# A change to a kernel

A Trainium2 kernel in raw Bass. Each change is traced through the code before it is run; then its result is given, and at the end why.

## The inputs

From the reference program:

~~~python
D_MODEL = 1024
BATCH = 1
SEQ = 256
DEPTH = 2
EPS = 1e-6
HEAD_DIM = 64
Q_BLOCK = 128
LRU_WIDTH = 512
LRU_BLOCKS = 8
LRU_BLOCK = LRU_WIDTH // LRU_BLOCKS
CONV_WIDTH = 4
LRU_C = 8.0
NSA_HEADS = 8
NSA_KV_GROUPS = 2
NSA_HPG = NSA_HEADS // NSA_KV_GROUPS
CMP_LEN = 32
CMP_STRIDE = 16
CMP_HIDDEN = 128
SLC_LEN = 64
SLC_TOPN = 8
WIN = 512
FORCE_SCORE = 1e4
DSA_HEADS = 16
DSA_KV_HEADS = 2
DSA_HPG = DSA_HEADS // DSA_KV_HEADS
IDX_HEADS = 8
IDX_DIM = 64
IDX_TOPK_MAX = 256
D_FF = -(-8 * D_MODEL // (3 * 256)) * 256
NSA_Q = NSA_HEADS * HEAD_DIM
NSA_KV = NSA_KV_GROUPS * HEAD_DIM
IN0_SIZES = (LRU_WIDTH, LRU_WIDTH, NSA_Q, NSA_KV, NSA_KV, NSA_KV, NSA_KV, NSA_KV, NSA_KV, NSA_HEADS * 3)
IN0 = sum(IN0_SIZES)
MIX0 = LRU_WIDTH + NSA_Q
IN1_SIZES = (DSA_HEADS * HEAD_DIM, DSA_KV_HEADS * HEAD_DIM, DSA_KV_HEADS * HEAD_DIM, IDX_HEADS * IDX_DIM, IDX_DIM, IDX_HEADS)
IN1 = sum(IN1_SIZES)
MIX1 = DSA_HEADS * HEAD_DIM
CTX_LEN = 256
GRID_W = 64
SGU_HEADS = 4
def setup_inputs(seed=0):
    out = dict(first_inputs(seed))
    for name, value in second_inputs(seed + 1).items():
        if name != "x":
            out[name + "_2"] = value
    return out
def setup_inputs(seed=0):
    import zlib
    import numpy as np
    out = dict(_drawn_inputs(seed))
    spreads = {}
    factors = {'l0_norm_mix': 3.662,
     'l0_norm_ffn': 3.116,
     'l0_mod_b': 3.351,
     'l0_conv_b': 5.316,
     'l0_lru_ba': 8.0,
     'l0_lru_bx': 8.0,
     'l0_cmp_pe_k': 6.521,
     'l0_cmp_w1_k': 2.673,
     'l1_norm_mix': 3.104,
     'l1_norm_ffn': 3.239,
     'l1_mod_b': 3.961,
     'ctx_2': 3.563,
     'b_ada_2': 4.067,
     'sgu_norm_2': 8.0,
     'b_sgu_2': 8.0,
     'q_lora_norm_2': 8.0,
     'kv_lora_norm_2': 8.0,
     'q_norm_2': 8.0,
     'k_norm_2': 8.0}
    for name, (base, spread) in spreads.items():
        noise = np.random.default_rng([zlib.crc32(name.encode()), seed]).standard_normal(out[name].shape)
        drawn = base * np.exp(spread * noise) if base else spread * noise
        out[name] = __import__('jax').numpy.asarray(drawn.astype(out[name].dtype))
    for name, factor in factors.items():
        out[name] = (out[name] * factor).astype(out[name].dtype)
    return out
~~~

## The kernel

This version passes the check below. Parts that the changes do not touch are left out, as marked.

~~~python
from contextlib import ExitStack
import numpy as np
import concourse.bass as bass
from concourse import mybir
F32 = mybir.dt.float32
ACT = mybir.ActivationFunctionType
ALU = mybir.AluOpType
X = mybir.AxisListType.X
P = 128
D = 1024
DC = D // P
T = 256
NT = T // P
F = 2816
FC = F // P
EPS = 1e-6
HD = 64
TAKEN = -3e38
NEG = -1e30
FLOOR = -1e20
# ... lines 21 to 29 left out
MH, NOPE, ROPE = 4, 128, 64
QKD = NOPE + ROPE
# ... lines 32 to 35 left out
C_CAUSAL = C_CMP + NT * 256
C_IDENT = C_CAUSAL + P
# ... lines 38 to 69 left out
def ada(matrix, first=0, end=12):
# ... lines 71 to 88 left out
    for layer in range(2):
        for stream in ("ctx", "x"):
# ... lines 91 to 98 left out
def program(nc, A):
    ctx = ExitStack()
    with ctx:
        def sb(name, cols):
            return ctx.enter_context(nc.sbuf_tensor(name, [P, cols], F32))
        def sem(name):
            return ctx.enter_context(nc.semaphore(name))
        ring = sb("ring", SLOTS * SLOT)
        xT_ = sb("xT", DC * T)
        cT_ = sb("ctxT", DC * T)
# ... lines 109 to 114 stand in the diff
        csil_ = sb("csil", DC * 32)
        small = sb("small", 200)
        brow = sb("brow", 1024)
        SCR = 19456
        scr = sb("scr", SCR)
        banks = [ctx.enter_context(nc.psum_tensor(f"bank{i}", [P, 512], F32)) for i in range(8)]
        def v3(t, o, a, b):
            return t[:, o:o + a * b].rearrange("p (a b) -> p a b", a=a)
        csil, wrt = v3(csil_, 0, DC, 32), csil_
        xT, cT, hT = v3(xT_, 0, DC, T), v3(cT_, 0, DC, T), v3(hT_, 0, DC, T)
        causal = tab[:, 0:P]
        ident = tab[:, C_IDENT - C_CAUSAL:C_IDENT - C_CAUSAL + P]
# ... lines 127 to 137 left out
        def vec(name, c=0, n=1):
            return vecs[:, vcol[name] + c:vcol[name] + c + n]
        MODO = [0, 48, 96, 192]
# ... lines 141 to 170 left out
        pe_to_dve, dve_read = sem("pe_to_dve"), sem("dve_read")
        pe_to_act, act_read = sem("pe_to_act"), sem("act_read")
        pe_phase, act_phase, dve_phase = sem("pe_phase"), sem("act_phase"), sem("dve_phase")
        dve_chain, act_chain = sem("dve_chain"), sem("act_chain")
        dve_made_for_pe, act_made_for_pe = sem("dve_made_for_pe"), sem("act_made_for_pe")
        dve_made_for_act, act_made_for_dve = sem("dve_made_for_act"), sem("act_made_for_dve")
# ... lines 177 to 184 left out
        scores_ready, negmax_ready, exp_done = sem("scores_ready"), sem("negmax_ready"), sem("exp_done")
# ... lines 186 to 192 left out
            def take(self, *shape):
                n = 1
                for s in shape:
                    n *= s
                ap = scr[:, self.at:self.at + n]
                self.at += n
                assert self.at <= SCR, self.at
                if len(shape) == 2:
                    ap = ap.rearrange("p (a b) -> p a b", a=shape[0])
                elif len(shape) == 3:
                    ap = ap.rearrange("p (a b c) -> p a b c", a=shape[0], b=shape[1])
                return ap
# ... lines 205 to 253 left out
        a2 = Arena(2304)
        kTn = a2.take(MH, 2 * T)
        kTr = a2.take(2, 2 * T)
        vv = a2.take(4, 512)
        uT = a2.take(2, T)
        vg = a2.take(NT, 256)
        fq = a2.take(NT, 256)
        cqT = a2.take(3, T)
        lsq = a2.take(4, T)
# ... lines 263 to 271 stand in the diff
        qsq = pt2.rearrange("p h (c t) -> p h c t", c=2)
        qrsq = a2.take(2, T)
        ra = a2.take(2, T)
        rb = a2.take(2, T)
        qTn = a2.take(MH, T)
        qTr = a2.take(2, T)
        wsT = a2.take(512)
        sgu_gain = brow[:, 0:256]
# ... lines 280 to 301 left out
        def source(key):
# ... lines 303 to 325 left out
            if kind == "out":
                layer, half = key[1:]
# ... lines 328 to 362 left out
        def _(sp):
# ... lines 364 to 389 left out
            def load_rows(layer):
                sp.dma_start(sgu_gain, A["sgu_norm_2"][layer:layer + 1, :].to_broadcast([P, 256]))\
                    .then_inc(row_loads, 16)
                for h in range(MH):
                    lo = h % 2 * HD
                    sp.dma_start(sgu_bias[lo:lo + HD, h // 2, :],
                                 A["b_sgu_2"][layer, h:h + 1, :].to_broadcast([HD, P])).then_inc(row_loads, 16)
            k = 0
            while k < len(pieces):
                key = pieces[k]
                if key[0] == "moe":
                    layer, per = key[1], 12
                    with sp.Fori(0, NG) as g:
                        for m in range(per):
                            _, _, kind, _, s = pieces[k + m]
                            sp.wait_ge(slots_released, g * per + (k + m - SLOTS + 1))
                            for j in range(GE):
                                dst = slot(k + m)[:, j * 1024:(j + 1) * 1024]
                                if kind < 2:
                                    dst = dst.rearrange("p (s n) -> p s n", s=2)
                                sp.dma_start(dst, moe_source(layer, kind, g, s, j)).then_inc(
# ... lines 411 to 415 left out
                for (p0, p1), (o, n), src in source(key):
                    dst = slot(k)[p0:p1, o:o + n]
                    if len(src.shape) == 3:
                        dst = dst.rearrange("p (a b) -> p a b", a=src.shape[1])
                    sp.dma_start(dst, src).then_inc(slot_loaded[k % SLOTS], 16)
# ... lines 421 to 444 left out
        def _(pe):
# ... lines 446 to 449 left out
            def mm(out, lhsT, rhs, start=True, stop=True, signal=None):
                ins = nc.tensor.matmul(out, lhsT, rhs, start=start, stop=stop, skip_group_check=True)
                if signal is not None:
                    ins.then_inc(signal, 1)
                elif owed:
                    owed.pop(0)
                    ins.then_inc(slots_released, 1)
                return ins
            def turn(out, in_, signal=None):
                k = in_.shape[0]
                ins = nc.tensor.transpose(out, in_, ident[0:k, 0:k])
                if signal is not None:
                    ins.then_inc(signal, 1)
                return ins
            def barrier():
                n["phase"] += 1
                pe.drain().then_inc(pe_phase, 1)
                pe.wait_ge(act_phase, n["phase"])
                pe.wait_ge(dve_phase, n["phase"])
            def from_dve():
                n["from_dve"] += 1
                pe.wait_ge(dve_made_for_pe, n["from_dve"])
# ... lines 472 to 474 left out
            def bank_for_dve():
                k = n["dve"]
                n["dve"] += 1
                if k >= 2:
                    pe.wait_ge(dve_read, k - 1)
                return banks[k % 2]
# ... lines 481 to 569 left out
            def ffn(layer, extra):
                keys = ffn_pieces(layer, extra)
# ... lines 572 to 614 left out
            def attention(N, S, V, n_blocks, pt_, pr_, fill=()):
                u0 = n["unit"]
                for i in range(N + 3):
                    if i < N:
                        u = u0 + i
                        if u >= 2:
                            pe.wait_ge(exp_done, u - 1)
                        S(i, banks[4 + u % 2])
                    if 2 <= i < N + 2:
                        u = u0 + i - 2
                        pe.wait_ge(probs_ready, u + 1)
                        if u >= 2:
                            pe.wait_ge(turned_copied, u - 1)
                        nb = n_blocks(i - 2)
                        for b in range(nb):
                            turn(banks[6 + u % 2][:, b * P:(b + 1) * P],
                                 pr_[:, u % 2, b * P:(b + 1) * P], turned if b == nb - 1 else None)
                    if i >= 3:
                        u = u0 + i - 3
                        pe.wait_ge(turned_copied, u + 1)
                        V(i - 3, pt_[:, u % 2, :])
                    if fill and i % 2 == 1 and i // 2 < len(fill):
                        ada_pieces([fill[i // 2]], i // 2 == len(fill) - 1)
                n["unit"] += N
# ... lines 639 to 748 left out
            def S(i, b):
                qt, c, g = units[i]
                nk, lo = (qt + 1) * P, g * HD
# ... lines 752 to 822 left out
            def S1(i, b):
                qt, cp, g = units1[i]
                nk, lo = (qt + 1) * P, g * HD
# ... lines 826 to 852 left out
            def mixers(layer, stream):
                full_ = stream == 1 or layer == 0
# ... lines 855 to 902 left out
                for t in range(NT):
                    b = bank_for_act()
                    mm(b[:, :], cqT[:, 2, t * P:(t + 1) * P], wukv[:, :, 1, :], signal=pe_to_act)
                if full_:
                    for h in range(MH):
                        for c in range(2):
                            mm(banks[4 + h % 2][:, h // 2 * T:(h // 2 + 1) * T],
                               wuq[:, c, h * QKD:h * QKD + NOPE], cqT[:, c, :], start=(c == 0),
                               stop=(c == 1), signal=pe_made_for_act if c and h == MH - 1 else None)
                    b = bank_for_act()
                    for h in range(MH):
                        lo = h % 2 * HD
                        for c in range(2):
                            mm(b[lo:lo + HD, h // 2 * T:(h // 2 + 1) * T],
# ... lines 917 to 932 stand in the diff
                from_act()
                head_sums(qsq, lambda c: qrsq[:, c, :])
                tb = use(("tab",))
                dftn = tb[:, C_DFTN:C_DFTN + 1024].rearrange("p (t s n) -> p t s n", t=NT, s=2)
                dftd = tb[:, C_DFTD:C_DFTD + 256].rearrange("p (s n) -> p s n", s=2)
                for c in range(2):
                    b = bank_for_dve()
                    for s in range(2):
                        for t in range(NT):
                            mm(b[:, s * T:(s + 1) * T], fq[:, t, c * P:(c + 1) * P], dftn[:, t, s, :],
# ... lines 943 to 948 stand in the diff
                            h = 2 * c + g
                            mm(b[g * HD:(g + 1) * HD, c * T + t * P:c * T + (t + 1) * P],
# ... lines 951 to 957 stand in the diff
                for c in range(2):
                    b = bank_for_dve()
                    for s in range(2):
                        mm(b[:, 0:T], dftd[:, s, :], acs[:, s, c, :], start=(s == 0), stop=(s == 1),
                           signal=pe_to_dve if s else None)
                nk = 2 * T if stream else T
                units2 = mla_units()
                def S2(i, b):
                    qt, h = units2[i]
                    c, lo = h // 2, h % 2 * HD
                    mm(b[:, 0:nk], qTn[:, h, qt * P:(qt + 1) * P], kTn[:, h, 0:nk], start=True, stop=False)
                    mm(b[:, 0:nk], qTr[lo:lo + HD, c, qt * P:(qt + 1) * P], kTr[lo:lo + HD, c, 0:nk],
                       start=False, stop=True, signal=scores_ready)
                def V2(i, ptu):
# ... lines 972 to 1024 left out
            def experts(layer, streams):
# ... lines 1026 to 1032 left out
                with pe.Fori(0, NG) as g:
# ... lines 1034 to 1053 left out
                    pe.drain().then_inc(gu_done, 1)
# ... lines 1055 to 1076 left out
                    pe.drain().then_inc(y_ready, 1)
# ... lines 1078 to 1097 left out
        def _(act):
            n = {"act": 0, "phase": 0, "ln": 0, "chain": 0, "gu": 0, "unit": 0, "from_dve": 0,
                 "x": 0, "xn": 0, "ada": 0, "from_pe": 0}
            def barrier():
                n["phase"] += 1
                act.drain().then_inc(act_phase, 1)
                act.wait_ge(pe_phase, n["phase"])
                act.wait_ge(dve_phase, n["phase"])
            def link(ins):
                n["chain"] += 1
                ins.then_inc(act_chain, 1)
                act.wait_ge(act_chain, n["chain"])
            def job():
                k = n["act"]
                n["act"] += 1
                act.wait_ge(pe_to_act, k + 1)
                return banks[2 + k % 2]
            def from_dve():
                n["from_dve"] += 1
                act.wait_ge(dve_made_for_act, n["from_dve"])
            def norm(src, dst, xn_, B, std_, sq, chunks=True, scale=None):
                k = n["ln"]
                n["ln"] += 1
                for c in range(DC):
# ... lines 1122 to 1124 left out
                    nc.scalar.activation(sq[:, c, :], src[:, c, :], ACT.Square).then_inc(squares_ready, 1)
                act.wait_ge(var_ready, k + 1)
                nc.scalar.activation(std_, std_, ACT.Sqrt).then_inc(std_ready, 1)
                for c in range(DC if B else 0):
                    n["xn"] += 1
                    act.wait_ge(xn_ready, n["xn"])
                    nc.scalar.activation(dst[:, c, :], xn_[:, c, :], ACT.Identity, bias=B(c),
                                         scale=scale(c) if scale else 1.0).then_inc(h_ready, 1)
            def ada_pieces(count):
                for _ in range(count):
# ... lines 1135 to 1139 left out
                    nc.scalar.copy(brow[:, (k % 2) * 512:(k % 2 + 1) * 512], banks[2][:, :])\
                        .then_inc(ada_copied, 1)
            def ffn(extra):
                at = ada_after(extra)
                for f in range(FC):
                    k = n["gu"]
                    n["gu"] += 1
                    act.wait_ge(gu_ready, k + 1)
                    if f >= 2:
                        act.wait_ge(act_ready, k - 1)
                    nc.scalar.activation(sil[:, k % 2, :], banks[k % 2][:, 0:T], ACT.Silu)\
                        .then_inc(silu_ready, 1)
# ... lines 1152 to 1157 stand in the diff
                        nb = nb_of(i - 2)
                        act.wait_ge(turned, u + 1)
                        nc.scalar.copy(pt_[:, u % 2, 0:nb * P], banks[6 + u % 2][:, 0:nb * P])\
                            .then_inc(turned_copied, 1)
                    if i < N:
                        u = u0 + i
                        nb = nb_of(i)
                        nk = nb * P // segs
                        act.wait_ge(negmax_ready, u + 1)
# ... lines 1167 to 1179 stand in the diff
            ins.then_inc(act_made_for_pe, 1)
            link(nc.scalar.activation(lam[:, 0:4], vec("l0_lru_lambda", 0, 4), ACT.Abs))
            link(nc.scalar.activation(lam[:, 4:8], lam[:, 0:4], ACT.Exp, scale=-1.0))
            nc.scalar.activation(lam[:, 8:12], lam[:, 4:8], ACT.Ln, bias=1.0).then_inc(act_made_for_dve, 1)
            ada_pieces(len(ADA_AT["start"]))
            from_dve()
            norm(xT, hT, xn, lambda c: mod(0, 0, c), std, hT, False)
            for m in range(LC):
                b = job()
                nc.scalar.activation(gg[:, m, :], b[:, 0:T], ACT.Gelu_apprx_tanh).then_inc(act_read, 1)
            for m in range(4):
                b = job()
                nc.scalar.copy(q0[:, m, :], b[:, 0:T]).then_inc(act_read, 1)
            b = job()
            nc.scalar.copy(ks0, b[:, 0:T]).then_inc(act_read, 1)
            b = job()
            nc.scalar.copy(vs0, b[:, 0:T].rearrange("p (a b) -> p a b", a=2)).then_inc(act_read, 1)
            b = job()
            nc.scalar.copy(kw0, b[:, 0:T]).then_inc(act_read, 1)
            b = job()
            nc.scalar.copy(vw0, b[:, 0:T].rearrange("p (a b) -> p a b", a=2)).then_inc(act_read, 1)
            b = job()
            nc.scalar.activation(gts.rearrange("p t h k -> p (t h k)"), b[:, 0:48], ACT.Sigmoid)\
                .then_inc(act_read, 1)
            for m in range(LC):
                b = job()
                nc.scalar.activation(rr[:, m, :], b[:, 0:T], ACT.Sigmoid, bias=vec("l0_lru_ba", m))
                nc.scalar.activation(ii[:, m, :], b[:, T:2 * T], ACT.Sigmoid, bias=vec("l0_lru_bx", m))\
                    .then_inc(act_read, 1)
            act.wait_ge(act_read, n["act"])
# ... lines 1210 to 1212 left out
            ins.then_inc(act_made_for_dve, 1)
# ... lines 1214 to 1217 left out
            ins.then_inc(act_read, 1)
            act.drain().then_inc(act_made_for_pe, 1)
            from_dve()
            nc.scalar.activation(th, th, ACT.Sqrt).then_inc(act_made_for_dve, 1)
            for t in range(NT):
                from_dve()
                nc.scalar.activation(pc[:, t], pc[:, t], ACT.Exp, scale=HD ** -0.5).then_inc(act_made_for_dve, 1)
# ... lines 1225 to 1232 left out
            for m in range(1, 8, 2):
                b = job()
                nc.scalar.copy(q1[:, m, :], b[:, 0:T]).then_inc(act_read, 1)
            b = job()
            nc.scalar.copy(k1, b[:, 0:T]).then_inc(act_read, 1)
            for m in (1, 3):
                b = job()
                nc.scalar.copy(qi[:, m, :], b[:, 0:T]).then_inc(act_read, 1)
            barrier()
            for t in range(NT):
                for m in range(4):
# ... lines 1244 to 1247 left out
                    nc.scalar.activation(rel[:, k % 2, :], b[:, :], ACT.Relu, scale=HD ** -0.5)\
                        .then_inc(act_read, 1)
                    act.drain().then_inc(act_made_for_dve, 1)
# ... lines 1251 to 1256 left out
            def mixers(layer, stream):
                full_ = stream == 1 or layer == 0
# ... lines 1259 to 1270 left out
                act.drain().then_inc(act_made_for_pe, 1)
                from_dve()
                nc.scalar.activation(lrs, lrs, ACT.Sqrt).then_inc(act_made_for_dve, 1)
                ms = small[:, 112:114]
                if full_:
                    b = job()
                    nc.scalar.activation(uT, b[:, :].rearrange("p (c t) -> p c t", c=2),
                                         ACT.Gelu_apprx_tanh).then_inc(act_read, 1)
                    b = job()
                    nc.scalar.activation(vg, b[:, :].rearrange("p (c t) -> p c t", c=2),
                                         ACT.Gelu_apprx_tanh).then_inc(act_read, 1)
                    act.wait_ge(act_read, n["act"])
                    for t in range(NT):
                        nc.scalar.activation(qsq[:, 0, t, :], vg[:, t, :], ACT.Square,
                                             accum_out=ms[:, t:t + 1])
# ... lines 1286 to 1293 stand in the diff
                    nc.scalar.copy(vv[:, 2 * stream + t, :], b[:, :]).then_inc(act_read, 1)
# ... lines 1295 to 1306 stand in the diff
                    nc.scalar.activation(ms, ms, ACT.Sqrt)
                nc.scalar.activation(rk, rk, ACT.Sqrt)
# ... lines 1309 to 1318 stand in the diff
                from_dve()
                norm(src, mhT, mxn, lambda c: mod(2 + layer, 3, c, 1, cond), mstd, mhT, False,
                     lambda c: ac(8, c))
                for t in range(NT):
                    for half in range(2):
                        b = job()
                        nc.scalar.copy(xtok[:, t, half * 512:(half + 1) * 512], b[:, :]).then_inc(act_read, 1)
                act.drain().then_inc(act_made_for_pe, 1)
                from_dve()
                nc.scalar.activation(small[:, 128:128 + NT * NE], small[:, 128:128 + NT * NE], ACT.Exp)\
                    .then_inc(act_made_for_dve, 1)
                for c in range(1, DC, 2):
                    b = job()
                    nc.scalar.activation(xsT[stream][:, c, :], b[:, :], ACT.Identity, scale=ac(8, c),
                                         bias=mod(2 + layer, 3, c, 1, cond)).then_inc(act_read, 1)
# ... lines 1334 to 1361 left out
        def _(dve):
            n = {"dve": 0, "phase": 0, "ln": 0, "chain": 0, "gu": 0, "unit": 0, "from_act": 0, "acc": 0,
                 "ada": 0, "index": 0, "from_pe": 0}
            def barrier():
                n["phase"] += 1
                dve.drain().then_inc(dve_phase, 1)
                dve.wait_ge(pe_phase, n["phase"])
                dve.wait_ge(act_phase, n["phase"])
            def link(ins):
                n["chain"] += 1
                ins.then_inc(dve_chain, 1)
                dve.wait_ge(dve_chain, n["chain"])
            def job():
                k = n["dve"]
                n["dve"] += 1
                dve.wait_ge(pe_to_dve, k + 1)
                return banks[k % 2]
            def from_act():
                n["from_act"] += 1
                dve.wait_ge(act_made_for_dve, n["from_act"])
            tt, ts_, stt = nc.vector.tensor_tensor, nc.vector.tensor_scalar, nc.vector.scalar_tensor_tensor
            def bc(ap, axis, shape):
                return ap.unsqueeze(axis).to_broadcast(shape)
            def norm(src, dst, xn_, std_, A_=None):
# ... lines 1386 to 1388 left out
                ts_(std_, b[:, 0:T], 1.0 / D, EPS, ALU.mult, ALU.add).then_inc(var_ready, 1)
                dve.wait_ge(std_ready, k + 1)
                nc.vector.reciprocal(std_, std_).then_inc(dve_read, 1)
                dve.wait_ge(dve_read, n["dve"])
# ... lines 1393 to 1408 left out
            def ada_pieces(keys):
                for _, matrix, s in keys:
                    n["ada"] += 1
                    dve.wait_ge(ada_cols, n["ada"])
                    if matrix < 2:
                        src, dst = banks[3][:, 0:4], mods[:, MODO[matrix] + 4 * s:MODO[matrix] + 4 * s + 4]
                        bias = vec(f"l{matrix}_mod_b", 4 * s, 4)
                    else:
                        src = banks[3][:, 0:8].rearrange("p (a b) -> p a b", b=2)
                        o = MODO[matrix] + 8 * s
                        dst = mods[:, o:o + 8].rearrange("p (a b) -> p a b", b=2)
                        bias = bc(vec("b_ada_2", (matrix - 2) * 48 + 4 * s, 4), 2, [P, 4, 2])
                    tt(dst, src, bias, ALU.add).then_inc(ada_read, 1)
# ... lines 1422 to 1443 left out
            def attention(N, segs, pr_, scale, nb_of, sums, negs, gate, V, every, fill=()):
                u0 = n["unit"]
                rs = small[:, 94:98]
                for i in range(N + 3):
                    if i < N:
                        u = u0 + i
                        nk = nb_of(i) * P // segs
                        dve.wait_ge(scores_ready, u + 1)
                        ng = negs[:, (u % 2) * 2:(u % 2) * 2 + segs]
# ... lines 1453 to 1459 stand in the diff
                        dve.wait_ge(exp_done, u + 1)
                        sm = sums[:, (u % 2) * 2:(u % 2) * 2 + segs]
                        r = rs[:, (u % 2) * 2:(u % 2) * 2 + segs]
                        link(ts_(r, sm, 1e-30, None, ALU.max))
                        link(nc.vector.reciprocal(r, r))
                        if gate is not None:
                            link(tt(r, r, gate(i - 1), ALU.mult))
                        for s in range(segs):
                            p_ = pr_[:, u % 2, s * nk:(s + 1) * nk]
                            ins = ts_(p_, p_, r[:, s:s + 1], None, ALU.mult)
                        ins.then_inc(probs_ready, 1)
                    if i >= 3 and (i - 3) % every == every - 1:
                        b = job()
                        V(i - 3, b)
                    if fill and i % 2 == 1 and 1 <= i // 2 < len(fill):
                        ada_pieces([fill[i // 2 - 1]])
                        if i // 2 == len(fill) - 1:
# ... lines 1477 to 1482 stand in the diff
            nc.vector.tensor_reduce(selector[:, 0:3], ident.rearrange("p (j i) -> p i j", j=4)[:, 0:3, :],
                                    X, ALU.add)
            b = job()
            for t in range(3):
                rows = third_rows if t == 2 else sum(VEC_ROWS[m] for m in VEC_NAMES[t])
                nc.vector.tensor_copy(vecs[:, t * P:t * P + rows], b[:, t * P:t * P + rows])
            nc.vector.tensor_copy(peT, b[:, 384:448]).then_inc(dve_read, 1)
            dve.drain().then_inc(dve_made_for_act, 1)
            for dst in (xT, cT):
                for c in range(0, DC, 2):
                    b = job()
                    nc.vector.tensor_copy(dst[:, c:c + 2, :], b[:, :].rearrange("p (a b) -> p a b", a=2))\
                        .then_inc(dve_read, 1)
# ... lines 1496 to 1513 left out
            dve.drain().then_inc(dve_made_for_act, 1)
            norm(xT, hT, xn, std, lambda c: ac(0, c))
            link(nc.vector.memset(axp[:, :, 0:3], 0.0))
            for m in range(LC):
                b = job()
                nc.vector.tensor_copy(axp[:, m, 3:], b[:, 0:T]).then_inc(dve_read, 1)
                dve.wait_ge(dve_read, n["dve"])
# ... lines 1521 to 1527 left out
                ins.then_inc(dve_made_for_pe, 1)
            for kv in range(2):
# ... lines 1530 to 1538 left out
                ins.then_inc(dve_read, 1)
                dve.drain().then_inc(dve_made_for_pe, 1)
            from_act()
            link(tt(rr, aa, aa, ALU.mult))
            stt(th, rr, 1.0, th, ALU.add, ALU.mult).then_inc(dve_made_for_act, 1)
# ... lines 1544 to 1548 left out
            ins.then_inc(dve_read, 1)
            dve.drain().then_inc(dve_made_for_pe, 1)
# ... lines 1551 to 1553 left out
            dve.drain().then_inc(dve_chain, 1)
            n["chain"] += 1
            dve.wait_ge(dve_chain, n["chain"])
# ... lines 1557 to 1563 left out
            for t in range(NT):
                for g in range(2):
# ... lines 1566 to 1570 left out
                    tt(pc[:, t, 4 * g:4 * g + 4, :], s3, bc(mg, 2, [P, 4, 32]), ALU.subtract)\
                        .then_inc(dve_read, 1)
                dve.drain().then_inc(dve_made_for_act, 1)
# ... lines 1574 to 1578 left out
                tt(pc[:, t], pc[:, t], bc(sm8, 2, [P, 8, 32]), ALU.mult).then_inc(dve_made_for_pe, 1)
            for t in range(NT):
                b = job()
                nc.vector.tensor_copy(pcT[:, :, t * P:(t + 1) * P],
                                      b[:, 0:256].rearrange("p (a b) -> p a b", a=2)).then_inc(dve_read, 1)
            dve.drain().then_inc(dve_made_for_pe, 1)
            units = nsa_units()
            def V0(i, b):
                qt, c, g = units[i]
                nc.vector.tensor_copy(yT[:, 4 + c, qt * P:(qt + 1) * P], b[:, 0:P]).then_inc(dve_read, 1)
# ... lines 1589 to 1603 left out
            for m in range(0, 8, 2):
                b = job()
                nc.vector.tensor_copy(q1[:, m, :], b[:, 0:T]).then_inc(dve_read, 1)
            b = job()
            nc.vector.tensor_copy(v1, b[:, 0:T].rearrange("p (a b) -> p a b", a=2)).then_inc(dve_read, 1)
            for m in (0, 2):
                b = job()
                nc.vector.tensor_copy(qi[:, m, :], b[:, 0:T]).then_inc(dve_read, 1)
            b = job()
            nc.vector.tensor_copy(ki, b[:, 0:T]).then_inc(dve_read, 1)
            b = job()
            ts_(wi.rearrange("p t h -> p (t h)"), b[:, 0:16], IDX_HEADS ** -0.5, None, ALU.mult)\
                .then_inc(dve_read, 1)
            barrier()
            for t in range(NT):
# ... lines 1619 to 1632 left out
                nk = (t + 1) * P
# ... lines 1634 to 1642 left out
                tt(sel[:, t, nk - P:nk], sel[:, t, nk - P:nk], causal, ALU.add).then_inc(dve_made_for_pe, 1)
            units1 = dsa_units()
            def V1(i, b):
                qt, cp, g = units1[i]
                nc.vector.tensor_copy(yT[:, 2 * cp:2 * cp + 2, qt * P:(qt + 1) * P],
                                      b[:, 0:2 * P].rearrange("p (s t) -> p s t", s=2)).then_inc(dve_read, 1)
# ... lines 1649 to 1655 left out
            def mixers(layer, stream):
                full_ = stream == 1 or layer == 0
# ... lines 1658 to 1660 left out
                dve.drain().then_inc(dve_made_for_act, 1)
                norm(src, hT, xn, std, lambda c: ac(4, c))
                if full_:
                    b = job()
                    nc.vector.tensor_copy(fq, b[:, :].rearrange("p (t n) -> p t n", t=NT)).then_inc(dve_read, 1)
# ... lines 1666 to 1672 left out
                dve.drain().then_inc(dve_made_for_act, 1)
# ... lines 1674 to 1682 left out
                dve.drain().then_inc(dve_made_for_pe, 1)
                if full_:
                    b = job()
                    nc.vector.tensor_copy(wsT, b[:, :]).then_inc(dve_read, 1)
                rope = slot(index[("mla", layer)][stream])[:, 3072:3072 + 2 * T]
                cos, sin = rope[:, 0:T], rope[:, T:2 * T]
                if stream:
                    b = job()
                    tt(ra[:, 0, :], krg, cos, ALU.mult)
                    tt(rb[:, 0, :], b[:, 0:T], sin, ALU.mult).then_inc(dve_read, 1)
                    dve.drain().then_inc(dve_chain, 1)
                    n["chain"] += 1
                    dve.wait_ge(dve_chain, n["chain"])
                    tt(krg, ra[:, 0, :], rb[:, 0, :], ALU.add)
                ms = small[:, 112:114]
# ... lines 1698 to 1752 stand in the diff
                for c in range(2):
                    ins = tt(sg[:, c], b[:, c * T:(c + 1) * T].rearrange("p (t q) -> p t q", t=NT),
                             bc(sgu_bias[:, c, :], 1, [P, NT, P]), ALU.add)
                ins.then_inc(dve_read, 1)
                dve.drain().then_inc(dve_chain, 1)
                n["chain"] += 1
                dve.wait_ge(dve_chain, n["chain"])
                tt(yT[:, 0:2, :], qrsq, uT, ALU.mult)
                if stream:
                    b = job()
                    bv = b[:, :].rearrange("p (c t) -> p c t", c=2)
                    tt(rb, bv, bc(sin, 1, [P, 2, T]), ALU.mult).then_inc(dve_read, 1)
                    dve.wait_ge(dve_read, n["dve"])
                    tt(qTr, ra, rb, ALU.add)
                dve.drain().then_inc(dve_made_for_pe, 1)
                for c in range(2):
                    b = job()
                    nc.vector.tensor_copy(yT[:, 2 + c, :], b[:, 0:T]).then_inc(dve_read, 1)
                units2 = mla_units()
                nk = 2 * T if stream else T
# ... lines 1773 to 1779 stand in the diff
                cond = 0 if stream else 1
                link(scale_cols(8, 2 + layer, 4, cond))
                dve.drain().then_inc(dve_made_for_act, 1)
                norm(src, mhT, mxn, mstd)
                aff = small[:, 128:160].rearrange("p (t e) -> p t e", t=NT)
                place = small[:, 160:192].rearrange("p (t e) -> p t e", t=NT)
                m2 = small[:, 100:102]
                b = job()
                lg = b[:, 0:32].rearrange("p (t e) -> p t e", t=NT)
                link(nc.vector.tensor_reduce(m2, lg, X, ALU.max))
                tt(aff, lg, bc(m2, 2, [P, NT, NE]), ALU.subtract).then_inc(dve_read, 1)
                dve.drain().then_inc(dve_made_for_act, 1)
# ... lines 1792 to 1794 left out
                tt(aff, aff, bc(m2, 2, [P, NT, NE]), ALU.mult).then_inc(dve_made_for_pe, 1)
# ... lines 1796 to 1798 left out
                nc.vector.memset(zrow, 0.0).then_inc(dve_read, 1)
# ... lines 1800 to 1807 left out
                tt(prow, prow, arow, ALU.mult).then_inc(dve_made_for_pe, 1)
                b = job()
                nc.vector.tensor_copy(small[:, 160:192], b[:, 0:32]).then_inc(dve_read, 1)
                dve.drain().then_inc(dve_chain, 1)
                n["chain"] += 1
                dve.wait_ge(dve_chain, n["chain"])
# ... lines 1814 to 1819 left out
                ins.then_inc(dve_made_for_pe, 1)
                for c in range(0, DC, 2):
                    b = job()
                    ts_(xsT[stream][:, c, :], b[:, :], ac(8, c), mod(2 + layer, 3, c, 1, cond),
                        ALU.mult, ALU.add).then_inc(dve_read, 1)
                for half in range(2):
                    b = job()
                    nc.vector.tensor_copy(pgT[stream][:, 2 * half:2 * half + 2, :],
                                          b[:, :].rearrange("p (g t) -> p g t", g=2)).then_inc(dve_read, 1)
                barrier()
            def experts(layer, streams):
# ... lines 1831 to 1833 left out
                if layer == 0:
                    dve.drain().then_inc(y_read, 1)
                with dve.Fori(0, NG) as g:
                    for i, s in enumerate(streams):
                        dve.wait_ge(hid_silu, g * ns + (base_s + i + 1))
                        tt(hid[s], hid[s], banks[2 * s + 1][:, :], ALU.mult).then_inc(hid_ready, 1)
# ... lines 1840 to 1919 left out
~~~

## The check

Each version is built for the chip and then run in the instruction-level simulator with its race detector on. The run must end, and the outputs must be finite and agree with the reference within bounds. A version can fail by a data race, a semaphore race, a deadlock, NaN or inf, wrong values, a read of memory that it has not written, or a refusal by the build. The simulator fills memory that was never written with NaN and refuses most reads of bytes that still belong to an earlier tile. The race detector takes semaphore waits and drains, with what follows from them, as order. Queue order serves between TensorE's matmuls and transposes, except in the row-tile case below; on another engine it does not order a compute instruction's write after an earlier compute instruction's read, whatever the distance. It also counts as data races, when nothing orders them, two engines on one PSUM bank and 32-partition quadrant, reads included; two matmuls from different row tiles of one tiling mode into one bank and quadrant; and two Pool instructions in which different Q7 cores both read or both write the same 16 partitions, the cores being counted from each operand's start partition. A wait on an engine's compute instruction covers its earlier compute instructions. Most reads of SBUF or PSUM bytes last written under another tensor's name are refused, padding included.

## Change 1, to the kernel above

~~~diff
--- before.py
+++ after.py
@@ -109,6 +109,7 @@
         hT_ = sb("hT", DC * T)
         tab = sb("tab", C_ROPE - C_CAUSAL)
         ones = sb("ones", P)
+        halves = sb("halves", 64)
         vecs = sb("vecs", 2 * P + 56)
         mods = sb("mods", 48 * 6)
         acol = sb("acol", 72)
@@ -263,9 +264,9 @@
         lrs = a2.take(2, T)
         qraw = lrs
         krg = a2.take(T)
-        rk = a2.take(2, 2, T)
-        acs = rk
-        rq = a2.take(2, 2, T)
+        rk = a2.take(T)
+        rq = a2.take(T)
+        acs = a2.take(2, 2, T)
         pr2 = a2.take(2, 512)
         pt2 = a2.take(2, 512)
         ksq = pr2.rearrange("p h (c t) -> p h c t", c=2)
@@ -917,16 +918,26 @@
                                wuq[:, c, h * QKD + NOPE:(h + 1) * QKD], cqT[:, c, :], start=(c == 0),
                                stop=(c == 1), signal=pe_to_act if c and h == MH - 1 else None)
                 def head_sums(plain, rotated):
+                    b = bank_for_dve()
+                    for h in range(MH):
+                        g, c = h % 2, h // 2
+                        mm(b[32 * h:32 * h + 32, 0:T], ones[:, 0:32], plain[:, g, c, :], start=True, stop=False)
+                    for h in range(MH):
+                        g, c = h % 2, h // 2
+                        mm(b[32 * h:32 * h + 32, 0:T], halves[:, 32 * g:32 * g + 32], rotated(c),
+                           start=False, stop=True, signal=pe_to_dve if h == MH - 1 else None)
+                def spread_keys_rms():
+                    from_dve()
                     for g in range(2):
                         b = bank_for_dve()
                         for c in range(2):
-                            mm(b[:, c * T:(c + 1) * T], ones[:, :], plain[:, g, c, :], start=True, stop=False)
-                            mm(b[:, c * T:(c + 1) * T], ones[g * HD:(g + 1) * HD, :],
-                               rotated(c)[g * HD:(g + 1) * HD, :], start=False, stop=True,
-                               signal=pe_to_dve if c else None)
+                            h = 2 * c + g
+                            mm(b[:, c * T:(c + 1) * T], ident[:, 32 * h:32 * h + 1].to_broadcast([P, P]),
+                               rk, signal=pe_to_dve if c else None)
                 from_act()
                 head_sums(ksq, lambda c: lsq[:, 3, :])
                 if not full_:
+                    spread_keys_rms()
                     release()
                     settle()
                     return
@@ -943,6 +954,11 @@
                                start=(t == 0), stop=(t == 1), signal=pe_to_dve if s and t else None)
                 from_dve()
                 b = bank_for_dve()
+                for t in range(NT):
+                    turn(b[:, t * P:(t + 1) * P], rq[:, t * P:(t + 1) * P], pe_to_dve if t else None)
+                spread_keys_rms()
+                from_dve()
+                b = bank_for_dve()
                 for c in range(2):
                     for t in range(NT):
                         for g in range(2):
@@ -951,7 +967,6 @@
                                vg[:, t, h * HD:(h + 1) * HD], wsT[:, h * P:(h + 1) * P],
                                signal=pe_to_dve if c and t and g else None)
                 if stream:
-                    from_dve()
                     b = bank_for_dve()
                     mm(b[:, :], swap, qraw.rearrange("p c t -> p (c t)"), signal=pe_to_dve)
                 from_dve()
@@ -1152,6 +1167,7 @@
                     ada_pieces(at.get(f, 0))
             def attention(N, segs, pr_, pt_, scale, nb_of, sums, negs, fill=0):
                 u0 = n["unit"]
+                scale_of = scale if callable(scale) else lambda i: scale
                 for i in range(N + 2):
                     if i >= 2:
                         u = u0 + i - 2
@@ -1167,13 +1183,15 @@
                         for s in range(segs):
                             ins = nc.scalar.activation(
                                 pr_[:, u % 2, s * nk:(s + 1) * nk], banks[4 + u % 2][:, s * nk:(s + 1) * nk],
-                                ACT.Exp, bias=negs[:, (u % 2) * 2 + s:(u % 2) * 2 + s + 1], scale=scale,
+                                ACT.Exp, bias=negs[:, (u % 2) * 2 + s:(u % 2) * 2 + s + 1],
+                                scale=scale_of(i),
                                 accum_out=sums[:, (u % 2) * 2 + s:(u % 2) * 2 + s + 1])
                         ins.then_inc(exp_done, 1)
                     if i % 2 == 1 and i // 2 < fill:
                         ada_pieces(1)
                 n["unit"] += N
             negs, sums = small[:, 84:88], small[:, 88:92]
+            rqs = small[:, 120:128]
             from_dve()
             for i, name in enumerate(("c", "c_2", "c_ctx_2")):
                 ins = nc.scalar.activation(csil[:, :, i], vec(name, 0, 8), ACT.Silu)
@@ -1286,8 +1304,10 @@
                     act.drain().then_inc(act_made_for_dve, 1)
                 from_pe()
                 for g in range(2):
-                    nc.scalar.activation(ksq[:, g], banks[6 + g][:, :].rearrange("p (c t) -> p c t", c=2),
-                                         ACT.Square)
+                    b = banks[6 + g][:, :].rearrange("p (c t) -> p c t", c=2)
+                    nc.scalar.activation(ksq[:, g], b, ACT.Square)
+                    nc.scalar.activation(kTn[:, g::2, T * stream:T * stream + T], b, ACT.Identity,
+                                         scale=vec("k_nope", layer))
                 act.drain().then_inc(act_made_for_pe, 1)
                 for t in range(NT):
                     b = job()
@@ -1295,12 +1315,14 @@
                 if full_:
                     from_pe()
                     for g in range(2):
-                        nc.scalar.activation(qsq[:, g], banks[4 + g][:, :].rearrange(
-                            "p (c t) -> p c t", c=2), ACT.Square)
+                        b = banks[4 + g][:, :].rearrange("p (c t) -> p c t", c=2)
+                        nc.scalar.activation(qsq[:, g], b, ACT.Square)
+                        nc.scalar.activation(qTn[:, g::2, :], b, ACT.Identity, scale=vec("q_nope", layer))
                     b = job()
                     b = b[:, :].rearrange("p (c t) -> p c t", c=2)
                     nc.scalar.activation(qrsq, b, ACT.Square)
-                    nc.scalar.copy(qraw, b).then_inc(act_read, 1)
+                    nc.scalar.activation(qraw if stream else qTr, b, ACT.Identity,
+                                         scale=vec("q_rope", layer)).then_inc(act_read, 1)
                     act.drain().then_inc(act_made_for_pe, 1)
                 from_dve()
                 if full_:
@@ -1309,10 +1331,11 @@
                 act.drain().then_inc(act_made_for_dve, 1)
                 if full_:
                     from_dve()
-                    nc.scalar.activation(rq, rq, ACT.Sqrt).then_inc(act_made_for_dve, 1)
+                    nc.scalar.activation(rqs, rqs, ACT.Sqrt).then_inc(act_made_for_dve, 1)
                     units2 = mla_units()
                     nk = 2 * T if stream else T
-                    attention(len(units2), 1, pr2, pt2, QKD ** -0.5, lambda i: nk // P, sums, negs)
+                    attention(len(units2), 1, pr2, pt2, lambda i: rqs[:, i:i + 1], lambda i: nk // P, sums,
+                              negs)
             def route(layer, stream):
                 src = xT if stream else cT
                 cond = 0 if stream else 1
@@ -1453,7 +1476,10 @@
                         link(nc.vector.tensor_reduce(
                             ng, banks[4 + u % 2][:, 0:segs * nk].rearrange("p (s k) -> p s k", s=segs),
                             X, ALU.max))
-                        ts_(ng, ng, FLOOR, -scale, ALU.max, ALU.mult).then_inc(negmax_ready, 1)
+                        if callable(scale):
+                            ts_(ng, ng, scale(i), None, ALU.mult).then_inc(negmax_ready, 1)
+                        else:
+                            ts_(ng, ng, FLOOR, -scale, ALU.max, ALU.mult).then_inc(negmax_ready, 1)
                     if 1 <= i <= N:
                         u = u0 + i - 1
                         nk = nb_of(i - 1) * P // segs
@@ -1477,6 +1503,11 @@
                             ada_pieces([fill[-1]])
                 n["unit"] += N
             negs, sums = small[:, 84:88], small[:, 88:92]
+            rqs, neg_rqs = small[:, 120:128], small[:, 100:108]
+            nc.vector.memset(halves[0:HD, 0:32], 1.0)
+            nc.vector.memset(halves[0:HD, 32:64], 0.0)
+            nc.vector.memset(halves[HD:P, 0:32], 0.0)
+            nc.vector.memset(halves[HD:P, 32:64], 1.0)
             nc.vector.memset(csil_[:, :], 0.0)
             nc.vector.memset(ones[:, :], 1.0).then_inc(dve_made_for_pe, 1)
             dve.wait_ge(loads, N_LOADS)
@@ -1698,55 +1729,47 @@
                 if full_:
                     from_act()
                     ts_(ms, ms, 1.0 / 256, EPS, ALU.mult, ALU.add)
-                for g in range(2):
-                    b = job()
-                    ts_(rk[:, g], b[:, :].rearrange("p (c t) -> p c t", c=2), 1.0 / QKD, EPS, ALU.mult,
-                        ALU.add).then_inc(dve_read, 1)
+                b = job()
+                ts_(rk, b[:, 0:T], 1.0 / QKD, EPS, ALU.mult, ALU.add).then_inc(dve_read, 1)
                 dve.drain().then_inc(dve_made_for_act, 1)
                 if full_:
-                    for g in range(2):
+                    b = job()
+                    ts_(rq, b[:, 0:T], 1.0 / QKD, EPS, ALU.mult, ALU.add).then_inc(dve_read, 1)
+                    dve.wait_ge(dve_read, n["dve"])
+                    dve.drain().then_inc(dve_made_for_pe, 1)
+                    for c in range(2):
                         b = job()
-                        ts_(rq[:, g], b[:, :].rearrange("p (c t) -> p c t", c=2), 1.0 / QKD, EPS, ALU.mult,
-                            ALU.add).then_inc(dve_read, 1)
-                    dve.drain().then_inc(dve_made_for_act, 1)
+                        nc.vector.tensor_copy(acs[:, :, c, :], b[:, :].rearrange("p (s n) -> p s n", s=2))\
+                            .then_inc(dve_read, 1)
                 from_act()
+                nc.vector.reciprocal(rk, rk).then_inc(dve_made_for_pe, 1)
                 if full_:
-                    nc.vector.reciprocal(ms, ms)
-                link(nc.vector.reciprocal(rk, rk))
-                if full_:
+                    link(nc.vector.reciprocal(ms, ms))
                     dve.wait_ge(row_loads, 16 * (2 + 5 * (layer + 1)))
                     for t in range(NT):
                         stt(vg[:, t, :], vg[:, t, :], ms[:, t:t + 1], sgu_gain, ALU.mult, ALU.mult)
                     dve.drain().then_inc(dve_made_for_pe, 1)
+                    b = job()
+                    nc.vector.tensor_copy(rqs.rearrange("p (t h) -> p t h", t=NT),
+                                          b[:, 0:T].rearrange("p (t h r) -> p t h r", t=NT, h=MH)[:, :, :, 0])\
+                        .then_inc(dve_read, 1)
+                    dve.drain().then_inc(dve_made_for_act, 1)
                 keys = slice(T * stream, T * stream + T)
                 for g in range(2):
-                    stt(kTn[:, g::2, keys], banks[6 + g][:, :].rearrange("p (c t) -> p c t", c=2),
-                        vec("k_nope", layer), rk[:, g], ALU.mult, ALU.mult)
+                    b = job()
+                    spread = b[:, :].rearrange("p (c t) -> p c t", c=2)
+                    tt(kTn[:, g::2, keys], kTn[:, g::2, keys], spread, ALU.mult)
                     half = slice(g * HD, (g + 1) * HD)
-                    tt(kTr[half, :, keys], bc(krg[half], 1, [HD, 2, T]), rk[half, g], ALU.mult)
+                    tt(kTr[half, :, keys], bc(krg[half], 1, [HD, 2, T]), spread[half], ALU.mult)\
+                        .then_inc(dve_read, 1)
                 if not full_:
                     return
                 from_act()
-                link(nc.vector.reciprocal(rq, rq))
-                dst = qraw if stream else qTr
-                for g in range(2):
-                    half = slice(g * HD, (g + 1) * HD)
-                    ins = stt(dst[half], qraw[half], vec("q_rope", layer)[half], rq[half, g],
-                              ALU.mult, ALU.mult)
-                if stream:
-                    dve.drain().then_inc(dve_made_for_pe, 1)
-                for g in range(2):
-                    stt(qTn[:, g::2, :], banks[4 + g][:, :].rearrange("p (c t) -> p c t", c=2),
-                        vec("q_nope", layer), rq[:, g], ALU.mult, ALU.mult)
+                link(nc.vector.reciprocal(rqs, rqs))
+                ts_(neg_rqs, rqs, -QKD ** -0.5, None, ALU.mult)
+                link(ts_(rqs, rqs, QKD ** -0.5, None, ALU.mult))
                 if stream:
                     link(tt(ra, qraw, bc(cos, 1, [P, 2, T]), ALU.mult))
-                dve.drain().then_inc(dve_chain, 1)
-                n["chain"] += 1
-                dve.wait_ge(dve_chain, n["chain"])
-                for c in range(2):
-                    b = job()
-                    nc.vector.tensor_copy(acs[:, :, c, :], b[:, :].rearrange("p (s n) -> p s n", s=2))\
-                        .then_inc(dve_read, 1)
                 dve.drain().then_inc(dve_made_for_pe, 1)
                 b = job()
                 sg = qrsq.rearrange("p c (t q) -> p c t q", t=NT)
@@ -1773,7 +1796,8 @@
                 def V2(i, b):
                     qt, h = units2[i]
                     nc.vector.tensor_copy(yT[:, 4 + h, qt * P:(qt + 1) * P], b[:, 0:P]).then_inc(dve_read, 1)
-                attention(len(units2), 1, pr2, QKD ** -0.5, lambda i: nk // P, sums, negs, None, V2, 1)
+                attention(len(units2), 1, pr2, lambda i: neg_rqs[:, i:i + 1], lambda i: nk // P, sums, negs,
+                          None, V2, 1)
                 residual(src, lambda c: mod(2 + layer, 2, c, 1, cond), False)
             def route(layer, stream):
                 src = xT if stream else cT
~~~

### Trace

1. Hunks in order.
 - New SBUF tensor `halves` [P,64].
 - Arena: `rk` and `rq` shrink to T columns each; `acs` gets its own 4T columns.
 - PE `head_sums`: one bank, four 32-row outputs. New `spread_keys_rms`: `from_dve`, two banks.
 - PE: `turn` of `rq`, then the spread, then another `from_dve`; the `from_dve` under `if stream` goes.
 - ACT attention: callable scale; `rqs = small[:, 120:128]`.
 - ACT writes gained `kTn`, `qTn` and `qraw`/`qTr`; its Sqrt moves from `rq` to `rqs`.
 - DVE attention: negated maximum through `scale(i)`; `neg_rqs = small[:, 100:108]`; four memsets of `halves`.
 - DVE mixers: reordered jobs, transposed `rqs`, in-place product on `kTn`.
 - DVE passes `neg_rqs[:, i:i + 1]` to attention.

2. `halves`. The memsets write all 128 rows and 64 columns, before `memset(ones...)` with `.then_inc(dve_made_for_pe, 1)`. A wait on that instruction covers the earlier ones. Columns 0:32 are one on rows 0 to 63, and columns 32:64 are one on rows 64 to 127. Growth is 256 bytes per partition; the ring size is not printed, so no total can be formed. The arena falls from 2048 to 1536 columns over these three names.

3. `head_sums`. For h=0, g=0 and c=0, and `b[0:32, 0:256]` gets `ones[:, 0:32]` times `plain[:,0,0,:]`, start=True. For h=3, g=1 and c=1, on rows 96 to 127. Does a later start wipe an earlier group? The Trainium skill's PSUM page states that the clear covers the bank times the quadrants written; each h owns one quadrant, so the sums survive. All matmuls use K=128, hence no differing row tiles. The skill allows output starts 0/32/64/96. The second loop selects the correct rope half by `32 * g`. The signal is on the last matmul.

4. Spread. `ident[:, 32*h:32*h+1].to_broadcast([P, P])` is one at row 32h for every output column, so the output is `rk[32h, t]` on all partitions. `rk` is finite on all 128 rows, so zero products bring no NaN. Output c*T for h=2c+g matches `kTn[:, g::2, keys]`.

5. DVE bank jobs, full case. PE order: key sums, query sums, two DFT banks, turn, two spreads, SGU, optional swap. DVE order: `rk`, `rq`, two `acs` copies, `rqs`, two spreads, `sg`, optional `bv`. Each job has one `dve_read` increment; in the spread loop it sits on the second `tt`, after the first read. Counts agree. In the short case both sides have key sums and two spreads.

6. `dve_made_for_pe` within the changed part. DVE: 1 after `rq`, 2 on the `rk` reciprocal, 3 after `vg`, 4 before `sg`, 5 after `qTr`. PE: 1 before the turn, 2 in the spread, 3 before SGU, 4 before the DFT second stage, whose operand `acs` is complete by then. The fifth is left to an unseen wait. Against the old text, non-stream rises by two on each side, while stream rises by one on each side (PE plus two minus one). The short case adds one on both sides. No deadlock appears.

7. `dve_made_for_act` and `act_made_for_dve`. DVE drains after `rk` and after the `rqs` copy; ACT waits twice. ACT increments for `ms` squares, for `rk`/`ms` roots and for `rqs`; DVE has three matching `from_act()` calls. ACT's root of `rk` needs only the first drain, so the spread does not depend on the second.

8. ACT writes `kTn` and `qTn` from banks 6+g and 4+g, then drains to `act_made_for_pe`. PE waits before the head sums; DVE reaches `kTn` only after a spread signal, which follows. Is `qraw` ordered for the swap after its `from_dve` went? ACT writes it before the drain that PE waits for ahead of `head_sums(qsq...)`, so yes. DVE reads `qraw` after that same chain.

9. `rqs` layout. The turned bank is token by (32h+r); `"p (t h r)"` with r=32 at index 0 gives [P,2,4] and column 4t+h. Attention uses column i; `mla_units` is left out, so its order cannot be checked. `qT*` is now without the RMS factor, which enters as a positive row scale in the exponent and the negated maximum. Rotation is linear, so the factor may follow it. The numbers agree.

10. The final scaling on DVE:
 `link(nc.vector.reciprocal(rqs, rqs))`
 `ts_(neg_rqs, rqs, -QKD ** -0.5, None, ALU.mult)`
 `link(ts_(rqs, rqs, QKD ** -0.5, None, ALU.mult))`
 The first `link` orders the reciprocal before both readers. The second instruction then reads `small[:, 120:128]` and the third writes those 8 columns. What orders that write after that read? The second carries no increment. The wait inside the last `link` is issued after the third instruction, so it orders later ones only. No drain or wait lies between them. By the check's terms, DVE queue order does not order a write after an earlier read. This is an unordered read and write of the same SBUF bytes, first met in the first full `mixers` call (layer 0, ctx), and in every later one.

11. Could the in-place form excuse it? The third instruction's own read and write are one instruction, but the pair in question spans two. Nor does another engine intervene: ACT's root on `rqs` is behind `from_act()`, and ACT's next read waits for `negmax_ready`. Elsewhere the code separates such pairs, for example `krg` read, drain, `dve_chain` wait, `krg` written. The suspicion stands.

12. Remaining places. `neg_rqs` is complete before attention, because the wait of the last `link` covers the earlier instruction. `m2 = small[:, 100:102]` is rewritten in `route` after drains. `ra` is linked before its later use. `sg` overwrites `qrsq` after PE's sums, whose signals DVE has awaited. `link(nc.vector.reciprocal(ms, ms))` precedes the `vg` scaling. These close.

13. Weighing. Bank counts, handshakes, layouts and arithmetic hold on the printed lines; the unit order is unseen. The one fault found is the write of `rqs` after the unlinked read by the `neg_rqs` instruction. It depends on no schedule, since no edge joins the two instructions. The forecast is a data race reported on `small[:, 120:128]` in the first full mixer.

Verdict before the run: it fails with a data race (chance of passing: 12 in 100).

### Result

The version passed the check.

## Why change 1 passed

A near version was refused by the build:

~~~text
AssertionError: scalar_tensor_tensor: in0 and in1 cannot both be in PSUM; an instruction reads at most one non-scalar input from PSUM (copy one to SBUF first)
  line 1940, in kernel: program(nc, aps)
  line 1382, in program: @block.vector
  line 1877, in _: mixers(layer, 0)
  line 1759, in mixers: stt(kTn[:, g::2, keys], banks[6 + g][:, :].rearrange("p (c t) -> p c t", c=2),
~~~

From that version to this one:

~~~diff
--- before.py
+++ after.py
@@ -1305,6 +1305,8 @@
                 from_pe()
                 for g in range(2):
-                    nc.scalar.activation(ksq[:, g], banks[6 + g][:, :].rearrange("p (c t) -> p c t", c=2),
-                                         ACT.Square)
+                    b = banks[6 + g][:, :].rearrange("p (c t) -> p c t", c=2)
+                    nc.scalar.activation(ksq[:, g], b, ACT.Square)
+                    nc.scalar.activation(kTn[:, g::2, T * stream:T * stream + T], b, ACT.Identity,
+                                         scale=vec("k_nope", layer))
                 act.drain().then_inc(act_made_for_pe, 1)
                 for t in range(NT):
@@ -1757,6 +1759,5 @@
                     b = job()
                     spread = b[:, :].rearrange("p (c t) -> p c t", c=2)
-                    stt(kTn[:, g::2, keys], banks[6 + g][:, :].rearrange("p (c t) -> p c t", c=2),
-                        vec("k_nope", layer), spread, ALU.mult, ALU.mult)
+                    tt(kTn[:, g::2, keys], kTn[:, g::2, keys], spread, ALU.mult)
                     half = slice(g * HD, (g + 1) * HD)
                     tt(kTr[half, :, keys], bc(krg[half], 1, [HD, 2, T]), spread[half], ALU.mult)\
~~~

The riskiest place is the key scaling. The RMS factor used to be `rk` in SBUF; `spread_keys_rms` now leaves it in a PSUM bank, while the raw keys also sit in PSUM, in `banks[6 + g]`.

The near version gave both to one `stt`. The build refused: "in0 and in1 cannot both be in PSUM". That message states the deciding rule. The PSUM page of the Trainium skill agrees, adding that trn2 reads the second such input as zeros without an error.

Here ScalarE first writes `kTn[:, g::2, T * stream:T * stream + T]` from the bank with `scale=vec("k_nope", layer)`. VectorE then runs `tt(kTn[:, g::2, keys], kTn[:, g::2, keys], spread, ALU.mult)`, with only `spread` in PSUM. The companion `tt` reads `krg` from SBUF.

Order holds: ScalarE's `act.drain().then_inc(act_made_for_pe, 1)` precedes PE's `from_act()` before `head_sums(ksq, ...)`, and VectorE reaches `kTn` only through later PE signals.

The pass also shows that the `neg_rqs`/`rqs` pair was not reported. No message says why. The check's text says queue order does not order a write after an earlier read there, yet the run reported nothing on this pair. The Vector page describes a pipe flush between operations but adds that an operation which is not held starts earlier, so it does not settle whether the pair is harmless on a chip (not run).

The trace in hindsight. Step 10 went wrong. It quoted `ts_(neg_rqs, rqs, -QKD ** -0.5, None, ALU.mult)` and `link(ts_(rqs, rqs, QKD ** -0.5, None, ALU.mult))`, saw correctly that no wait lies between them, and assumed the detector must report them. Step 11 tested the in-place form and the other engines and compared the pair with the `krg` code; none of these shows that the detector reports the pair. Step 13 then called the fault schedule-independent, a certainty that the run contradicts. The passing version does contain the pair.

The printed code offers no wait that closes it, so this result could have lowered the confidence, not supplied a closing line.

No step checked where the inputs of the new VectorE products live. Step 8 covered the order of the `kTn` writes and step 5 the bank counts, but neither noted that moving the factor to PSUM makes an SBUF copy of the keys or of the factor necessary. The recounts in steps 2, 5 and 6 hold.

To carry over. When a change moves a factor from SBUF to PSUM, check every VectorE instruction that multiplies by it for a second tensor input in PSUM. Treat an unlinked same-engine write after a read as a doubt to weigh, not as a certain report, only where, as here, the writing instruction itself reads exactly the columns that the earlier one read and overwrites them in place.
